# A change to a kernel

A Trainium2 kernel in raw Bass. Each change is traced through the code before it is run; then its result is given, and at the end why.

## The inputs

From the reference program:

~~~python
D_MODEL = 1024
BATCH = 1
SEQ = 256
DEPTH = 2
CHUNK = 64
CONV_CH = 512
CONV_WIDTH = 3
GLA_HEADS = 4
GLA_DK = 64
GLA_DV = 128
GLA_KW = GLA_HEADS * GLA_DK
GLA_VW = GLA_HEADS * GLA_DV
GATE_RANK = 16
GATE_NORMALIZER = 16.0
GATE_LOG_MIN = -1.0
MIX_WIDTH = CONV_CH + GLA_VW
IN_WIDTH = 3 * CONV_CH + 2 * GLA_KW + 2 * GLA_VW + GATE_RANK
IN_SPLITS = (
    CONV_CH,
    2 * CONV_CH,
    3 * CONV_CH,
    3 * CONV_CH + GLA_KW,
    3 * CONV_CH + 2 * GLA_KW,
    3 * CONV_CH + 2 * GLA_KW + GLA_VW,
    3 * CONV_CH + 2 * GLA_KW + 2 * GLA_VW,
)
D_FF = 2816
N_EXPERTS = 8
TOP_K = 2
D_FF_EXPERT = 2816
N_DENSE = (DEPTH + 1) // 2
N_MOE = DEPTH // 2
DEEPNORM_ALPHA = (2.0 * DEPTH) ** 0.25
DEEPNORM_BETA = (8.0 * DEPTH) ** -0.25
LN_EPS = 1e-5
RMS_EPS = 1e-6
N_A = DEPTH // 2
N_B = DEPTH - N_A
PLE_DIM = 256
FOX_HEADS = 16
FOX_HEAD_DIM = D_MODEL // FOX_HEADS
FOX_IN = 3 * D_MODEL + FOX_HEADS
FOX_GATE_BIAS = 3.0
MLA_HEADS = 16
QK_NOPE_DIM = 128
BLOCK_Q = 128
def setup_inputs(seed=0):
    out = dict(first_inputs(seed))
    for name, value in second_inputs(seed + 1).items():
        if name != "x":
            out[name + "_2"] = value
    return out
def setup_inputs(seed=0):
    import zlib
    import numpy as np
    out = dict(_drawn_inputs(seed))
    spreads = {}
    factors = {'gk_b': 8.0,
     'gla_norm_w': 5.828,
     'ple_b_gate_2': 8.0,
     'fox_b_f_2': 44.576,
     'mla_q_norm_2': 8.0,
     'kv_norm_2': 8.0}
    for name, (base, spread) in spreads.items():
        noise = np.random.default_rng([zlib.crc32(name.encode()), seed]).standard_normal(out[name].shape)
        drawn = base * np.exp(spread * noise) if base else spread * noise
        out[name] = __import__('jax').numpy.asarray(drawn.astype(out[name].dtype))
    for name, factor in factors.items():
        out[name] = (out[name] * factor).astype(out[name].dtype)
    return out
~~~

## The kernel

This version passes the check below. Parts that the changes do not touch are left out, as marked.

~~~python
from contextlib import ExitStack
import numpy as np
# ... lines 3 to 8 stand in the diff
AX = mybir.AxisListType
P = 128
S = 256
T = S // P
D = 1024
KD = D // P
DEPTH = 2
# ... lines 16 to 30 left out
FF = 2816
FU = 256
NU = FF // FU
EXPERTS = 8
# ... lines 35 to 40 left out
NOPE = 128
ROPE = 64
VH = 128
QLORA = 384
# ... lines 45 to 54 stand in the diff
for _name, _w in (("ident", P), ("shift1", P), ("shift2", P), ("cross1", P), ("cross2", P), ("cum", P),
                  ("suffix", P), ("tri", P), ("ones", P), ("causal", P), ("chunks", 2), ("experts", EXPERTS),
                  ("cos", T * ROPE // 2), ("sin", T * ROPE // 2), ("minushalf", T * HEADS)):
# ... lines 58 to 79 left out
    half = ROPE // 2
# ... lines 81 to 86 left out
class Tally:
    DELTA = {
# ... lines 89 to 92 left out
        "tr16": dict(tg=8),
        "gla": dict(g=22, tg=4, w=7, act=8, dve=6, pool=2, acc=1, free=1, src=1),
# ... lines 95 to 137 stand in the diff
    plan = stages()
    tallies = [Tally()]
    for kind, _ in plan:
        tallies.append(tallies[-1].after(kind))
    steps = [(kind, arg, t, plan[max(i - 1, 0)][0]) for i, ((kind, arg), t) in enumerate(zip(plan, tallies))]
    with ExitStack() as ctx:
        def sb(name, cols, dt=F32, rows=P):
            return ctx.enter_context(nc.sbuf_tensor(name, [rows, cols], dt))
        def sem(name):
            return ctx.enter_context(nc.semaphore(name))
        G = ctx.enter_context(nc.psum_tensor("G", [P, 2, 512], F32))
        TB = ctx.enter_context(nc.psum_tensor("TB", [P, 2, 512], F32))
        A = ctx.enter_context(nc.psum_tensor("A", [P, 4, 512], F32))
        wide = [sb(f"wide{i}", WSLOT) for i in range(RW)]
        down = [sb(f"down{i}", DSLOT) for i in range(RD)]
        xs = sb("x_tok", T * D)
        x = xs[:, :].rearrange("p (t c) -> p t c", t=T)
        lnp = sb("ln_params", 2 * D)
        con = sb("con", NCONST)
# ... lines 157 to 167 stand in the diff
        ident, ones = C("ident"), C("ones")
        def area(at, *shape):
            size = 1
            for s in shape:
                size *= s
            v = arena[:, at:at + size]
            if len(shape) == 2:
                v = v.rearrange("p (a b) -> p a b", a=shape[0])
            if len(shape) == 3:
                v = v.rearrange("p (a b c) -> p a b c", a=shape[0], b=shape[1])
            return v
        uT = area(0, 16, S)
        src = area(4096, T, D)
# ... lines 181 to 189 left out
        mod = area(BIG, 6, D)
        proj = area(BIG + 6144, T, 3088)
        convw = area(BIG + 12320, WIDTH, CONV)
        gnw = area(BIG + 13856, DV)
        glowT = area(BIG + 13984, S)
# ... lines 195 to 202 stand in the diff
        qrT = area(BIG + 12288, MLA_H // 2, S)
        cq = area(BIG, T, QLORA)
# ... lines 205 to 226 left out
        hid = hbuf[:, :].rearrange("p (b t f) -> p b t f", b=2, t=T)
        hidT = hT[:, :].rearrange("p (b f s) -> p b f s", b=2, f=2)
        sgt = sg[:, :].rearrange("p (t f) -> p t f", t=T)
# ... lines 230 to 247 left out
        route = small[:, 200:216].rearrange("p (t e) -> p t e", t=T)
        rtmp = small[:, 216:232].rearrange("p (t e) -> p t e", t=T)
        condB = area(4096, KD, P)
        g_done = sem("g_done")
        g_read = sem("g_read")
        t_done = sem("t_done")
        t_evac = sem("t_evac")
        acc_done = sem("acc_done")
        acc_free = sem("acc_free")
        down_used = sem("down_used")
        act_ready = sem("act_ready")
# ... lines 259 to 262 left out
        act_step = sem("act_step")
        wide_full = [sem(f"wide_full{i}") for i in range(RW)]
        down_full = [sem(f"down_full{i}") for i in range(RD)]
        s_con = sem("con_loaded")
        s_x = sem("x_loaded")
        s_c = sem("c_loaded")
        s_rout = sem("router_loaded")
        s_ada = sem("ada_bias_loaded")
        s_gla = sem("gla_params_loaded")
        s_ln = sem("ln_params_loaded")
# ... lines 273 to 281 stand in the diff
            if arg == "dense":
                return I["ffn_w_gate"][0], I["ffn_w_up"][0], I["ffn_w_down"][0]
# ... lines 284 to 288 left out
        def _(sp):
            released = []
            state_w = {"w": 0}
            def wait_slot():
                w = state_w["w"]
                if w >= RW:
                    s, v = released[w - RW]
                    sp.wait_ge(s, v)
            def fill(view_k, kt, cols, freed_by):
                wait_slot()
                w = state_w["w"]
                dst = wide[w % RW][:, 0:kt * cols].rearrange("p (k c) -> p k c", k=kt)
                cut = (kt + 1) // 2
                for a, b in ((0, cut), (cut, kt)):
                    sp.dma_start(dst[:, a:b], view_k[:, a:b]).then_inc(wide_full[w % RW], 16)
                released.append(freed_by)
# ... lines 305 to 316 stand in the diff
                    v = kview(I["ada_w"][arg])
                    for c in range(12):
# ... lines 319 to 324 left out
                elif kind in ("out1", "out2"):
                    name, i = arg
                    w_ap = {"w_out": I["w_out"], "fox": I["fox_w_o_2"], "mla": I["mla_w_o_2"]}[name][i]
                    v, kt = kview(w_ap), (KD if kind == "out1" else 2 * KD)
                    cols = WSLOT // kt
                    for c in range(D // cols):
# ... lines 331 to 372 stand in the diff
                    v = kview(I["fox_w_in_2"][0])
                    for c in range(6):
# ... lines 375 to 377 left out
                elif kind == "mla":
                    fill(kview(I["mla_w_dq_2"][0]), KD, QLORA, (g_done, n.g + 2))
                    v = I["mla_w_uq_2"][0].rearrange("(k p) h d -> p k (h d)", p=P)
                    cols = 4 * (NOPE + ROPE)
# ... lines 382 to 395 left out
        def _(pe):
            def open_g(g):
                if not isinstance(g, int) or g >= 2:
                    pe.wait_ge(g_read, g - 1)
            def open_t(tg):
                if not isinstance(tg, int) or tg >= 2:
                    pe.wait_ge(t_evac, tg - 1)
# ... lines 403 to 406 left out
            def mm(o, lhsT, rhs, start, stop):
                return nc.tensor.matmul(o, lhsT, rhs, start=start, stop=stop, skip_group_check=True)
            def tok(t):
                return slice(t * P, (t + 1) * P)
            def project(g, t, aT, kt, rhs_of, cols):
                open_g(g)
                for k in range(kt):
                    last = mm(G[:, g % 2, 0:cols], aT[:, k, tok(t)], rhs_of(k), k == 0, k == kt - 1)
                return last.then_inc(g_done, 1)
# ... lines 416 to 425 left out
            def attention(n, g0, tg0, act0, heads, rows, scores_of, vcols, free0):
                todo = [(t, h) for t in range(T) for h in range(heads)]
                per_t = len(todo) // T
                for i in range(len(todo) + 2):
# ... lines 430 to 437 left out
                    if i >= 2:
                        t, h = todo[i - 2]
                        pe.wait_ge(t_evac, tg0 + i - 1)
                        if i == 2:
                            pe.wait_ge(acc_free, free0)
                        if vcols == VH and t and h == 0:
                            pe.wait_ge(acc_free, free0 + 1)
# ... lines 445 to 449 left out
                            v = fv
                        for b in range(t + 1):
# ... lines 452 to 505 stand in the diff
                    if arg == 0:
                        pe.wait_ge(dve_ready, 1)
                    else:
                        pe.wait_ge(cond_again, 1)
                    for c in range(12):
                        g = n.g + c
                        wide_ready(n.w + c)
                        open_g(g)
                        wv = slot(n.w + c, KD, 512)
# ... lines 515 to 523 stand in the diff
                elif kind == "gla":
                    pe.wait_ge(t_evac, n.tg)
                    for c in range(6):
                        wide_ready(n.w + c)
                        wv = slot(n.w + c, KD, 512)
# ... lines 529 to 605 left out
                elif kind in ("out1", "out2"):
                    pe.wait_ge(t_evac, n.tg)
                    pe.wait_ge(acc_free, n.free)
                    kt = KD if kind == "out1" else 2 * KD
                    cols = WSLOT // kt
                    for c in range(D // cols):
                        wide_ready(n.w + c)
                        wv = slot(n.w + c, kt, cols)
                        half, at = divmod(c * cols, 512)
                        for t in range(T):
                            for k in range(kt):
                                last = mm(A[:, 2 * t + half, at:at + cols], uT[:, k, tok(t)], wv[:, k, :],
                                          k == 0, k == kt - 1)
# ... lines 619 to 634 stand in the diff
                    wv = slot(n.w, KD, KVLORA + ROPE)
                    for t in range(T):
# ... lines 637 to 640 left out
                elif kind == "fox":
                    pe.wait_ge(t_evac, n.tg)
                    for c in range(4):
                        wide_ready(n.w + c)
                        wv = slot(n.w + c, KD, 512)
# ... lines 646 to 746 left out
        def _(act):
# ... lines 748 to 751 left out
            def link(ins):
                step[0] += 1
                ins.then_inc(act_step, 1)
                act.wait_ge(act_step, step[0])
# ... lines 756 to 763 left out
            def sum_squares(g, t, h, cols, junk, signal):
                ins = nc.scalar.activation(junk, G[:, g % 2, h * cols:(h + 1) * cols], ACT.Square,
                                           accum_out=ssq[:, t, h:h + 1])
                if signal:
                    ins.then_inc(act_ready, 1)
            def attention(n, g0, tg0, act0):
                for i in range(33):
                    if i < 32:
                        t, h = divmod(i, 16)
                        act.wait_ge(g_read, g0 + i + 1)
                        nc.scalar.activation(probs[:, i % 2, 0:P * (t + 1)], scores[:, i % 2, 0:P * (t + 1)], ACT.Exp,
                                             bias=nmax[:, i % 2:i % 2 + 1], accum_out=rsum[:, t, h:h + 1]) \
                            .then_inc(act_ready, 1)
# ... lines 777 to 805 stand in the diff
                elif kind == "gla":
                    evac(n.tg, glowT[0:RANK, :], S, RANK)
# ... lines 808 to 811 left out
                    for t in range(T):
                        g = n.g + 16 + t
                        act.wait_ge(g_done, g + 1)
                        nc.scalar.activation(e3[:, t, 0:2 * KW], G[:, g % 2, 0:2 * KW], ACT.Exp)
                        nc.scalar.activation(e3[:, t, 2 * KW:3 * KW], G[:, g % 2, 0:KW], ACT.Exp, scale=-1.0) \
                            .then_inc(act_ready, 1)
                    evac(n.tg + 2, gqT)
                    evac(n.tg + 3, gkT)
                    for t in range(T):
                        act.wait_ge(g_read, n.g + 16)
                        nc.scalar.activation(proj[:, t, C_H:C_H + VW], proj[:, t, C_G:C_G + VW], ACT.Silu) \
                            .then_inc(act_ready, 1)
                    for t in range(T):
                        g = n.g + 20 + t
                        act.wait_ge(g_done, g + 1)
# ... lines 827 to 835 stand in the diff
                elif kind == "kvdown":
                    for t in range(T):
                        act.wait_ge(g_done, n.g + t + 1)
# ... lines 839 to 861 left out
        def _(pool):
# ... lines 863 to 897 left out
            for kind, arg, n, _ in steps:
# ... lines 899 to 901 left out
                    root(n.dve, 1)
                elif kind == "ln":
# ... lines 904 to 918 stand in the diff
            V = nc.vector
            step = [0]
            def link(ins):
                step[0] += 1
                ins.then_inc(dve_step, 1)
                dve.wait_ge(dve_step, step[0])
            def copy_out(g, dst, cols, scale=None):
                dve.wait_ge(g_done, g + 1)
                if scale is None:
                    V.tensor_copy(flat(dst), G[:, g % 2, 0:cols]).then_inc(g_read, 1)
# ... lines 929 to 968 left out
            def weighted(n, t, fox):
                dve.wait_ge(acc_done, n.acc + (1 if fox or t == 0 else 2))
                dve.wait_ge(act_ready, n.act + 2 + 16 * (t + 1))
                if fox:
                    link(V.reciprocal(rinv[:, :, :], rsum[:, :, :]))
                    for b in range(4):
                        tt, half = divmod(b, 2)
# ... lines 976 to 979 left out
                    last.then_inc(acc_free, 1)
                    dve.wait_ge(acc_free, n.free + 1)
                else:
                    link(V.reciprocal(rinv[:, t, :], rsum[:, t, :]))
                    for b in range(4):
                        last = V.tensor_tensor(
                            src2[:, t, b * 512:(b + 1) * 512].rearrange("p (h d) -> p h d", h=4),
                            A[:, b, :].rearrange("p (h d) -> p h d", h=4),
# ... lines 988 to 1010 stand in the diff
                    dve.wait_ge(act_ready, 1)
                    V.tensor_copy(condB, condT.unsqueeze(2).to_broadcast([P, KD, P])).then_inc(dve_ready, 1)
                    dve.wait_ge(s_x, 16)
                elif kind == "ada":
                    if arg:
                        V.tensor_copy(condB, condT.unsqueeze(2).to_broadcast([P, KD, P])).then_inc(cond_again, 1)
                    dve.wait_ge(s_ada, 16 * (arg + 1))
                    for c in range(12):
                        g = n.g + c
                        dst = mod[:, c // 2, (c % 2) * 512:(c % 2 + 1) * 512]
# ... lines 1021 to 1029 left out
                elif kind == "gla":
# ... lines 1031 to 1087 left out
                    for t in range(T):
# ... lines 1089 to 1094 left out
                        last.then_inc(g_read, 1)
                        dve.wait_ge(g_read, g + 1)
                        last = V.tensor_tensor(y, y, proj[:, t, C_H:C_H + VW], ALU.mult)
# ... lines 1098 to 1109 stand in the diff
                            if how == "mod":
                                link(V.scalar_tensor_tensor(out=delta, in0=mod[:, which, :], scalar=1.0, in1=acc,
                                                            op0=ALU.add, op1=ALU.mult))
                            else:
                                dve.wait_ge(act_ready, n.act - 1 + t)
# ... lines 1115 to 1126 left out
                    V.tensor_copy(nmax[0:1, 0:1], mv[0:1, 0, 0:1]).then_inc(acc_free, 1)
                    dve.wait_ge(s_ln, 32 * (n.ln + 1))
                    for t in range(T):
# ... lines 1130 to 1133 left out
                        last = V.scalar_tensor_tensor(out=xt, in0=xt, scalar=rstd[:, t, 0:1], in1=lnp[:, D:2 * D],
                                                      op0=ALU.mult, op1=ALU.add)
# ... lines 1136 to 1144 stand in the diff
                    dve.wait_ge(g_read, n.g + 2)
                    for t in range(T):
# ... lines 1147 to 1151 left out
                    dve.wait_ge(act_ready, n.act + 1)
# ... lines 1153 to 1253 left out
~~~

## The check

Each version is built for the chip and then run in the instruction-level simulator with its race detector on. The run must end, and the outputs must be finite and agree with the reference within bounds. A version can fail by a data race, a semaphore race, a deadlock, NaN or inf, wrong values, a read of memory that it has not written, or a refusal by the build. The simulator fills memory that was never written with NaN and refuses most reads of bytes that still belong to an earlier tile.

## Change 1, to the kernel above

~~~diff
--- before.py
+++ after.py
@@ -3,6 +3,7 @@
 import concourse.bass as bass
 from concourse import mybir
 F32 = mybir.dt.float32
+F32R = mybir.dt.float32r
 U32 = mybir.dt.uint32
 ALU = mybir.AluOpType
 ACT = mybir.ActivationFunctionType
@@ -45,10 +46,11 @@
 KVLORA = 256
 THETA = 10000.0
 MASKED = -1e30
-RW = 4
+RW = 2
 RD = 2
 WSLOT = 4096
 DSLOT = 2048
+PAIR = 2 * NU
 NEED_WIDE = 32
 CONST_COLS = {}
 _col = 0
@@ -95,43 +97,43 @@
         "out1": dict(w=2, acc=2),
         "out2": dict(w=4, acc=4),
         "ln": dict(dve=2, pool=2, free=1, src=1, ln=1),
-        "ffn": dict(g=2 * NU, tg=NU, w=NU, d=NU, act=2 * NU),
-        "moe": dict(g=2 * NU * EXPERTS, tg=NU * EXPERTS, w=NU * EXPERTS, d=NU * EXPERTS, act=2 * NU * EXPERTS),
+        "trs8": dict(tg=4, act=4),
+        "ffn": dict(g=2 * NU, tg=NU, w=NU, d=NU, act=3 * NU, lo=6 * NU),
+        "moe": dict(g=2 * NU * EXPERTS, tg=NU * EXPERTS, w=NU * EXPERTS, d=NU * EXPERTS, act=3 * NU * EXPERTS,
+                    lo=6 * NU * EXPERTS, free=EXPERTS),
         "router": dict(g=2, act=1, dve=1),
         "kvdown": dict(g=2, tg=2, w=1, act=2, dve=3, pool=2),
         "fox": dict(g=24 + 32, tg=1 + 32, w=7, act=2 + 32, dve=2, acc=1, free=1, src=1),
         "mla": dict(g=2 + 24 + 24 + 32, tg=2 + 4 + 32, w=7, act=2 + 32, dve=3, pool=2, acc=2, free=2, src=1),
         "ple": dict(g=4, tg=1, w=3, act=2, acc=1),
     }
-    FIELDS = ("g", "tg", "w", "d", "act", "dve", "pool", "acc", "free", "src", "ln")
     def __init__(self):
         self.g = self.tg = self.w = self.d = self.act = self.dve = 0
-        self.pool = self.acc = self.free = self.src = self.ln = 0
+        self.pool = self.acc = self.free = self.src = self.ln = self.lo = 0
     def after(self, kind):
         new = Tally()
-        e = dict(self.DELTA[kind])
-        new.g, new.tg = self.g + e.pop("g", 0), self.tg + e.pop("tg", 0)
-        new.w, new.d = self.w + e.pop("w", 0), self.d + e.pop("d", 0)
-        new.act, new.dve = self.act + e.pop("act", 0), self.dve + e.pop("dve", 0)
-        new.pool, new.acc = self.pool + e.pop("pool", 0), self.acc + e.pop("acc", 0)
-        new.free, new.src = self.free + e.pop("free", 0), self.src + e.pop("src", 0)
-        new.ln = self.ln + e.pop("ln", 0)
+        e = self.DELTA[kind]
+        new.g, new.tg = self.g + e.get("g", 0), self.tg + e.get("tg", 0)
+        new.w, new.d = self.w + e.get("w", 0), self.d + e.get("d", 0)
+        new.act, new.dve = self.act + e.get("act", 0), self.dve + e.get("dve", 0)
+        new.pool, new.acc = self.pool + e.get("pool", 0), self.acc + e.get("acc", 0)
+        new.free, new.src = self.free + e.get("free", 0), self.src + e.get("src", 0)
+        new.ln, new.lo = self.ln + e.get("ln", 0), self.lo + e.get("lo", 0)
         return new
 def stages():
     plan = [("start", 0)]
     for l in range(DEPTH):
         plan += [("ada", l), ("mod", 0), ("tr8", "src"), ("gla", l), ("tr8", "src"), ("out1", ("w_out", l)),
-                 ("ln", ("mod", 2)), ("mod", 3), ("tr8", "src")]
+                 ("ln", ("mod", 2)), ("mod", 3), ("trs8", "src")]
         plan += [("ffn", "dense")] if l % 2 == 0 else [("router", 0), ("moe", 0)]
         plan += [("ln", ("mod", 5))]
     for i in range(DEPTH):
-        plan += [("tr8", "x")]
         if i:
-            plan += [("kvdown", 0)]
-        plan += [("ffn", ("ffn1", i)), ("ln", ("half", 0)), ("tr8", "x")]
+            plan += [("tr8", "x"), ("kvdown", 0)]
+        plan += [("trs8", "x"), ("ffn", ("ffn1", i)), ("ln", ("half", 0)), ("tr8", "x")]
         plan += [("mla", 0), ("tr16", "src"), ("out2", ("mla", 0))] if i else \
                 [("fox", 0), ("tr8", "src"), ("out1", ("fox", 0))]
-        plan += [("ln", ("plain", 0)), ("tr8", "x"), ("ffn", ("ffn2", i)), ("ln", ("half", 0)),
+        plan += [("ln", ("plain", 0)), ("trs8", "x"), ("ffn", ("ffn2", i)), ("ln", ("half", 0)),
                  ("tr8", "x"), ("ple", i), ("ln", ("gate", 0))]
     return plan
 def build(nc, I, out):
@@ -157,11 +159,23 @@
         sg = sb("silu_gate", T * FU)
         hbuf = sb("hidden", 2 * T * FU)
         hT = sb("hidden_T", 2 * 2 * S)
+        hT_at = nc.sbuf_base - 4 * 4 * S
         small = sb("small", 256)
         idx8 = sb("expert_idx", T * 8, U32)
         routw = sb("router_w", KD * EXPERTS)
         BIG = 2 * 4096
-        arena = sb("arena", BIG + 15360)
+        ARENA = BIG + 15360 + 768
+        arena = sb("arena", ARENA)
+        arena_at = nc.sbuf_base - 4 * ARENA
+        def split_tensor(name, cols, at):
+            return nc.alloc_sbuf_tensor_at(name, [P, cols], F32R, offset=at)
+        uh = split_tensor("u_hi", KD * S, arena_at)
+        ul = split_tensor("u_lo", KD * S, arena_at + 4 * 2048)
+        hth = split_tensor("hidden_hi", 2 * S, hT_at)
+        htl = split_tensor("hidden_lo", 2 * S, hT_at + 4 * 2 * S)
+        piece_at = [arena_at + 4 * (BIG + 1024 * j) for j in (0, 1, 2, 3, 4, 6, 7, 8, 9, 10, 11, 12)]
+        w_hi = [split_tensor(f"w_hi{j}", 1024, piece_at[2 * j]) for j in range(6)]
+        w_lo = [split_tensor(f"w_lo{j}", 1024, piece_at[2 * j + 1]) for j in range(6)]
         def C(name):
             a, b = CONST_COLS[name]
             return con[:, a:b]
@@ -195,8 +209,9 @@
         gkw2 = area(BIG + 14240, KW)
         gkb = area(BIG + 14496, KW)
         cqT = area(2048, 3, S)
-        ckvT = area(2816, 2, S)
-        krT = area(3328, S)
+        ckvT = area(BIG + 15360, 2, S)
+        krT = area(BIG + 15872, S)
+        moe_sum = area(BIG + 13312, T, D)
         qnT = area(BIG, MLA_H, S)
         knT = area(BIG + 4096, MLA_H, S)
         vtok = area(BIG + 8192, T, 2 * D)
@@ -273,9 +288,31 @@
         s_attn = sem("attn_params_loaded")
         s_ple = sem("ple_params_loaded")
         s_out = sem("out_stored")
+        hi_ready = sem("hi_ready")
+        lo_ready = sem("lo_ready")
+        up_used = sem("up_used")
+        down0_used = sem("down0_used")
         cond_again = sem("cond_again")
         def ring_count(base, n, depth, need):
             return base * (need // depth) + need * (n // depth + 1)
+        def up_pieces(c, j):
+            if isinstance(c, int) and c == 0:
+                return j + 1
+            return c * 6 + (j - 1)
+        def down_pieces(c, f, units):
+            if isinstance(c, int) and c == units - 1:
+                return 6 * units - 1 + f
+            return c * 6 + (9 + f)
+        def roll(eng, units, step):
+            step(0, 0)
+            step(1, 1)
+            with eng.Fori(0, (units - 3) // 2) as i:
+                for j in (2, 3):
+                    step(j, i * 2 + j)
+            step(units - 1, units - 1)
+        def straight(eng, units, step):
+            for c in range(units):
+                step(c, c)
         def flat(ap):
             return {2: lambda a: a, 3: lambda a: a.rearrange("p a b -> p (a b)")}[len(ap.shape)](ap)
         def swiglu(arg):
@@ -305,12 +342,13 @@
                 state_w["w"] = w + 1
             def kview(w_ap):
                 return w_ap.rearrange("(k p) c -> p k c", p=P)
-            def unit(slot, dslot, gate, up, dn, at):
+            def load_up(slot, gate, up, at):
                 gv = wide[slot][:, :].rearrange("p (k h f) -> p k h f", k=KD, h=2)
                 sp.dma_start(gv[:, :, 0], kview(gate)[:, :, bass.ds(at, FU)]).then_inc(wide_full[slot], 16)
                 sp.dma_start(gv[:, :, 1], kview(up)[:, :, bass.ds(at, FU)]).then_inc(wide_full[slot], 16)
-                return (down[dslot][:, :].rearrange("p (f c) -> p f c", f=2),
-                        dn[bass.ds(at, FU), :].rearrange("(f p) c -> p f c", p=P))
+            def load_down(dslot, dn, at):
+                sp.dma_start(down[dslot][:, :].rearrange("p (f c) -> p f c", f=2),
+                             dn[bass.ds(at, FU), :].rearrange("(f p) c -> p f c", p=P)).then_inc(down_full[dslot], 16)
             sp.dma_start(con[:, :], I["con"]).then_inc(s_con, 16)
             for kind, arg, n, _ in steps:
                 if kind == "ada":
@@ -331,42 +369,52 @@
                         fill(v[:, :, c * cols:(c + 1) * cols], kt, cols, (acc_done, n.acc + c + 1))
                 elif kind == "ffn":
                     gate, up, dn = swiglu(arg)
-                    def ffn_unit(j, c):
-                        dst, dsrc = unit((n.w + j) % RW, (n.d + j) % RD, gate, up, dn, c * FU)
-                        sp.wait_ge(down_used, n.d - RD + 1 + c) if n.d or j >= RD else None
-                        sp.dma_start(dst, dsrc).then_inc(down_full[(n.d + j) % RD], 16)
-                    peel = NU % RW
-                    for c in range(peel):
-                        wait_slot()
-                        ffn_unit(c, c)
-                        released.append((g_done, n.g + 2 * c + 2))
-                        state_w["w"] += 1
-                    wait_slot()
-                    with sp.Fori(0, NU // RW) as i:
-                        for j in range(RW):
-                            sp.wait_ge(g_done, i * (2 * RW) + (n.g + 2 * (peel + j - RW + 1)))
-                            ffn_unit(peel + j, i * RW + (peel + j))
-                    for c in range(peel, NU):
-                        released.append((g_done, n.g + 2 * c + 2))
-                    state_w["w"] += NU - peel
+                    def step_in(j, c):
+                        if j >= RW:
+                            sp.wait_ge(lo_ready, up_pieces(c - RW, 3) + n.lo)
+                        load_up((n.w + j) % RW, gate, up, c * FU)
+                        if j:
+                            down_in(j - 1, c - 1)
+                    def down_in(j, c):
+                        if j >= RD:
+                            sp.wait_ge(lo_ready, down_pieces(c - RD, 1, NU) + n.lo)
+                        load_down((n.d + j) % RD, dn, c * FU)
+                    for c in range(3):
+                        if c < RW:
+                            wait_slot()
+                            state_w["w"] += 1
+                            released.append((lo_ready, n.lo + up_pieces(c, 3)))
+                        step_in(c, c)
+                    with sp.Fori(0, (NU - 3) // 2) as i:
+                        for j in (3, 4):
+                            step_in(j, i * 2 + j)
+                    down_in(NU - 1, NU - 1)
+                    for c in range(RW, NU):
+                        released.append((lo_ready, n.lo + up_pieces(c, 3)))
+                    state_w["w"] += NU - RW
                 elif kind == "moe":
                     gates, ups, dns = I["moe_w_gate"][0], I["moe_w_up"][0], I["moe_w_down"][0]
-                    def moe_unit(e, at, u):
-                        dst, dsrc = unit((n.w + e) % RW, (n.d + e) % RD, gates[e], ups[e], dns[e], at)
-                        sp.wait_ge(down_used, u + (n.d - RD + 1))
-                        sp.dma_start(dst, dsrc).then_inc(down_full[(n.d + e) % RD], 16)
-                    for e in range(EXPERTS):
+                    for _ in range(RW):
                         wait_slot()
-                        moe_unit(e, 0, e)
-                        released.append((g_done, n.g + 2 * e + 2))
                         state_w["w"] += 1
-                    with sp.Fori(1, NU) as i:
-                        for e in range(EXPERTS):
-                            sp.wait_ge(g_done, i * (2 * EXPERTS) + (n.g + 2 * (e - RW + 1)))
-                            moe_unit(e, i * FU, i * EXPERTS + e)
-                    for u in range(EXPERTS, NU * EXPERTS):
-                        released.append((g_done, n.g + 2 * u + 2))
-                    state_w["w"] += (NU - 1) * EXPERTS
+                        released.append(None)
+                    with sp.Fori(0, EXPERTS // 2) as i:
+                        lo0 = i * (6 * PAIR) + n.lo
+                        for c in range(PAIR):
+                            sp.wait_ge(lo_ready, lo0 + up_pieces(c - RW, 3) if c >= RW else lo0)
+                            gate = gates[bass.ds(i * 2 + c // NU, 1)].rearrange("e d f -> (e d) f")
+                            up = ups[bass.ds(i * 2 + c // NU, 1)].rearrange("e d f -> (e d) f")
+                            load_up((n.w + c) % RW, gate, up, (c % NU) * FU)
+                            for b in ([c - 1] if c else []) + ([c] if c == PAIR - 1 else []):
+                                if b >= RD:
+                                    sp.wait_ge(lo_ready, lo0 + down_pieces(b - RD, 1, PAIR))
+                                dn = dns[bass.ds(i * 2 + b // NU, 1)].rearrange("e d f -> (e d) f")
+                                load_down((n.d + b) % RD, dn, (b % NU) * FU)
+                    for c in range(RW, NU * EXPERTS):
+                        in_last = c - (EXPERTS // 2 - 1) * PAIR
+                        released.append((lo_ready, n.lo + (EXPERTS // 2 - 1) * 6 * PAIR + up_pieces(in_last, 3))
+                                        if in_last >= 0 else None)
+                    state_w["w"] += NU * EXPERTS - RW
                 elif kind == "kvdown":
                     fill(kview(I["kv_w_down_2"]), KD, KVLORA + ROPE, (g_done, n.g + 2))
                 elif kind == "fox":
@@ -452,54 +500,61 @@
                             last = mm(o, pbT[:, i % 2, b, :], v[:, b, h * vcols:(h + 1) * vcols], b == 0, b == t)
                         if (i - 2) % per_t == per_t - 1 and (vcols == VH or t == T - 1):
                             last.then_inc(acc_done, 1)
-            def up_half(g, w, t, sl):
-                open_g(g)
-                wv = wide[sl][:, :].rearrange("p (k c) -> p k c", k=KD)
-                for k in range(KD):
-                    last = mm(G[:, t, :], uT[:, k, tok(t)], wv[:, k, :], k == 0, k == KD - 1)
-                last.then_inc(g_done, 1)
-            def turn_hidden(tg, par, g_after):
-                pe.wait_ge(g_read, g_after)
-                open_t(tg)
-                for f in range(2):
-                    for t in range(T):
-                        last = nc.tensor.transpose(TB[:, par, f * S + t * P:f * S + (t + 1) * P],
-                                                   hid[:, par, t, tok(f)], ident)
-                last.then_inc(t_done, 1)
-            def down_half(tg, par, dsl, full, first, final):
-                pe.wait_ge(t_evac, tg + 1)
-                pe.wait_ge(down_full[dsl], full)
-                dv = down[dsl][:, :].rearrange("p (f c) -> p f c", f=2)
-                for t in range(T):
+            uhv = uh[:, :].rearrange("p (k s) -> p k s", k=KD)
+            ulv = ul[:, :].rearrange("p (k s) -> p k s", k=KD)
+            hthv = hth[:, :].rearrange("p (f s) -> p f s", f=2)
+            htlv = htl[:, :].rearrange("p (f s) -> p f s", f=2)
+            def mm3(o, a_hi, a_lo, b_hi, b_lo, start, stop):
+                mm(o, a_hi, b_hi, start, False)
+                mm(o, a_hi, b_lo, False, False)
+                return mm(o, a_lo, b_hi, False, stop)
+            def run(n, units, walk, past, first_of, last_of, fresh_acc):
+                def up(j, c):
+                    for q in range(4):
+                        pe.wait_ge(lo_ready, past * 6 + up_pieces(c, q) + n.lo)
+                        if q == 0:
+                            open_g((c + past) * 2 + (n.g + 1))
+                        hi = w_hi[q][:, :].rearrange("p (k c) -> p k c", k=2)
+                        lo = w_lo[q][:, :].rearrange("p (k c) -> p k c", k=2)
+                        for kk in range(2):
+                            k = 2 * q + kk
+                            for t in range(T):
+                                last = mm3(G[:, t, :], uhv[:, k, tok(t)], ulv[:, k, tok(t)], hi[:, kk, :], lo[:, kk, :],
+                                           k == 0, k == KD - 1)
+                                if k == KD - 1:
+                                    last.then_inc(g_done, 1)
+                        if q < 3:
+                            last.then_inc(up_used, 1)
+                def down_product(j, c):
+                    if j in first_of:
+                        pe.wait_ge(acc_free, fresh_acc(j))
                     for f in range(2):
-                        for half in range(2):
-                            last = mm(A[:, 2 * t + half, :], hidT[:, par, f, tok(t)],
-                                      dv[:, f, half * 512:(half + 1) * 512], first and f == 0, final and f == 1)
-                last.then_inc(down_used, 1)
-            def ffn(n, total, body, peel):
-                def up_and_down(j, c, first):
-                    wr = n.w + j
-                    base = (c - j)
-                    pe.wait_ge(wide_full[wr % RW], ring_count(base, wr, RW, NEED_WIDE))
-                    up_half(c * 2 + n.g, wr, 0, wr % RW)
-                    if not first:
-                        turn_hidden(c + (n.tg - 1), (n.tg + j - 1) % 2, c * 2 + n.g)
-                    up_half(c * 2 + (n.g + 1), wr, 1, wr % RW)
-                    if not first:
-                        down_at(j - 1, c - 1, isinstance(c, int) and c == 1, False)
-                def down_at(j, c, opening, final):
-                    d = n.d + j
-                    down_half(c + n.tg, (n.tg + j) % 2, d % RD, ring_count(c - j, d, RD, 16), opening, final)
-                assert n.g % 2 == 0
-                for c in range(peel):
-                    if c == 1:
-                        pe.wait_ge(acc_free, n.free)
-                    up_and_down(c, c, c == 0)
-                with pe.Fori(0, (total - peel) // body) as i:
-                    for j in range(body):
-                        up_and_down(peel + j, i * body + (peel + j), False)
-                turn_hidden(n.tg + total - 1, (n.tg + total - 1) % 2, n.g + 2 * total)
-                down_at(total - 1, total - 1, False, True)
+                        pe.wait_ge(lo_ready, past * 6 + down_pieces(c, f, units) + n.lo)
+                        hi, lo = w_hi[4 + f], w_lo[4 + f]
+                        for t in range(T):
+                            for half in range(2):
+                                cols = slice(half * 512, half * 512 + 512)
+                                last = mm3(A[:, 2 * t + half, :], hthv[:, f, tok(t)], htlv[:, f, tok(t)],
+                                           hi[:, cols], lo[:, cols], j in first_of and f == 0, j in last_of and f == 1)
+                        last.then_inc(down_used if f else down0_used, 1)
+                def turn(j, c):
+                    tg = (c + past) + n.tg
+                    pe.wait_ge(g_read, (c + past) * 2 + (n.g + 2))
+                    open_t(tg)
+                    for f in range(2):
+                        for t in range(T):
+                            last = nc.tensor.transpose(TB[:, (n.tg + j) % 2, f * S + t * P:f * S + (t + 1) * P],
+                                                       hid[:, 0, t, tok(f)], ident)
+                    last.then_inc(t_done, 1)
+                def step(j, c):
+                    up(j, c)
+                    if j:
+                        pe.wait_ge(t_evac, (c + past) + n.tg)
+                        down_product(j - 1, c - 1)
+                    turn(j, c)
+                walk(pe, units, step)
+                pe.wait_ge(t_evac, past + (n.tg + units))
+                down_product(units - 1, units - 1)
             pe.wait_ge(s_con, 16)
             for kind, arg, n, before in steps:
                 if kind == "ada":
@@ -515,9 +570,11 @@
                         for k in range(KD):
                             last = mm(G[:, g % 2, :], condB[:, k, :], wv[:, k, :], k == 0, k == KD - 1)
                         last.then_inc(g_done, 1)
-                elif kind in ("tr8", "tr16"):
+                elif kind in ("tr8", "tr16", "trs8"):
                     pe.wait_ge(src_ready, n.src)
-                    kt = int(kind[2:])
+                    if kind == "trs8":
+                        pe.wait_ge(t_evac, n.tg)
+                    kt = 16 if kind == "tr16" else 8
                     view = x if arg == "x" else (src if kt == 8 else src2)
                     for j in range(kt // 2):
                         transposes(n.tg + j, [view[:, t, tok(2 * j + k)] for k in range(2) for t in range(T)])
@@ -619,16 +676,24 @@
                         last.then_inc(acc_done, 1)
                 elif kind == "ffn":
                     pe.wait_ge(t_evac, n.tg)
-                    ffn(n, NU, RW, NU % RW)
+                    run(n, NU, roll, 0, (0,), (NU - 1,), lambda j: n.free)
                 elif kind == "moe":
                     pe.wait_ge(t_evac, n.tg)
-                    ffn(n, NU * EXPERTS, EXPERTS, EXPERTS)
+                    with pe.Fori(0, EXPERTS // 2) as i:
+                        run(n, PAIR, straight, i * PAIR, (0, NU), (NU - 1, PAIR - 1),
+                            lambda j: i * 2 + (n.free + j // NU))
                 elif kind == "router":
                     pe.wait_ge(t_evac, n.tg)
                     pe.wait_ge(s_rout, 16)
                     rv = routw[:, :].rearrange("p (k e) -> p k e", k=KD)
                     for t in range(T):
-                        project(n.g + t, t, uT, KD, lambda k: rv[:, k, :], EXPERTS)
+                        g = n.g + t
+                        open_g(g)
+                        for k in range(KD):
+                            mm(G[:, g % 2, 0:EXPERTS], uhv[:, k, tok(t)].bitcast(F32), rv[:, k, :], k == 0, False)
+                            last = mm(G[:, g % 2, 0:EXPERTS], ulv[:, k, tok(t)].bitcast(F32), rv[:, k, :],
+                                      False, k == KD - 1)
+                        last.then_inc(g_done, 1)
                 elif kind == "kvdown":
                     pe.wait_ge(t_evac, n.tg)
                     wide_ready(n.w)
@@ -777,29 +842,53 @@
                     if i >= 1:
                         t = (i - 1) // 16
                         evac(tg0 + i - 1, pbT[:, (i - 1) % 2, 0:t + 1, :], P * (t + 1))
-            def ffn(n, total, body, peel):
-                def silu(c2, t):
-                    act.wait_ge(g_done, c2 + (n.g + t + 1))
-                    nc.scalar.activation(sgt[:, t, :], G[:, t, 0:FU], ACT.Silu).then_inc(act_ready, 1)
-                def turn(c, par):
-                    act.wait_ge(t_done, c + (n.tg + 1))
-                    nc.scalar.activation(hidT[:, par].rearrange("p f s -> p (f s)"), TB[:, par, :], ACT.Copy) \
-                        .then_inc(t_evac, 1)
-                def unit(j, c, first):
-                    silu(c * 2, 0)
-                    if not first:
-                        turn(c - 1, (n.tg + j - 1) % 2)
-                    silu(c * 2, 1)
-                for c in range(peel):
-                    unit(c, c, c == 0)
-                with act.Fori(0, (total - peel) // body) as i:
-                    for j in range(body):
-                        unit(peel + j, i * body + (peel + j), False)
-                turn(total - 1, (n.tg + total - 1) % 2)
+            def run(n, units, walk, past):
+                def piece(j, c, q):
+                    if q < 4:
+                        w = n.w + j
+                        act.wait_ge(wide_full[w % RW], ring_count((c - j) + past, w, RW, NEED_WIDE))
+                        raw = wide[w % RW][:, q * 1024:(q + 1) * 1024]
+                        if q < 3:
+                            act.wait_ge(up_used, (c + past) * 3 + (3 * n.d - 2 + q)) if j or n.d else None
+                        else:
+                            act.wait_ge(g_done, (c + past) * 2 + n.g)
+                    else:
+                        d = n.d + j
+                        act.wait_ge(down_full[d % RD], ring_count((c - j) + past, d, RD, 16))
+                        raw = down[d % RD][:, (q - 4) * 1024:(q - 3) * 1024]
+                        if n.d or j:
+                            act.wait_ge(down_used if q == 5 else down0_used, (c + past) + n.d)
+                    nc.scalar.activation(w_hi[q][:, :], raw, ACT.Copy).then_inc(hi_ready, 1)
+                def step(j, c):
+                    if j == 0:
+                        piece(0, c, 0)
+                        piece(0, c, 1)
+                    piece(j, c, 2)
+                    piece(j, c, 3)
+                    if j:
+                        piece(j - 1, c - 1, 4)
+                        piece(j - 1, c - 1, 5)
+                    if j < units - 1:
+                        piece(j + 1, c + 1, 0)
+                        piece(j + 1, c + 1, 1)
+                    for t in range(T):
+                        act.wait_ge(g_done, (c + past) * 2 + (n.g + t + 1))
+                        nc.scalar.activation(sgt[:, t, :], G[:, t, 0:FU], ACT.Silu).then_inc(act_ready, 1)
+                    act.wait_ge(t_done, (c + past) + (n.tg + 1))
+                    nc.scalar.activation(hth[:, :], TB[:, (n.tg + j) % 2, :], ACT.Copy).then_inc(act_ready, 1)
+                walk(act, units, step)
+                piece(units - 1, units - 1, 4)
+                piece(units - 1, units - 1, 5)
             for kind, arg, n, before in steps:
                 if kind == "start":
                     act.wait_ge(s_c, 16)
                     nc.scalar.activation(condT, cT, ACT.Silu).then_inc(act_ready, 1)
+                elif kind == "trs8":
+                    for j in range(4):
+                        tg = n.tg + j
+                        act.wait_ge(t_done, tg + 1)
+                        nc.scalar.activation(uh[:, j * 512:(j + 1) * 512], TB[:, tg % 2, :], ACT.Copy) \
+                            .then_inc(act_ready, 1)
                 elif kind in ("tr8", "tr16"):
                     for j in range(int(kind[2:]) // 2):
                         evac(n.tg + j, uT[:, 2 * j:2 * j + 2, :])
@@ -827,9 +916,10 @@
                         for h in range(HEADS):
                             sum_squares(g, t, h, DV, hbuf[:, t * VW + h * DV:t * VW + (h + 1) * DV], h == HEADS - 1)
                 elif kind == "ffn":
-                    ffn(n, NU, RW, NU % RW)
+                    run(n, NU, roll, 0)
                 elif kind == "moe":
-                    ffn(n, NU * EXPERTS, EXPERTS, EXPERTS)
+                    with act.Fori(0, EXPERTS // 2) as i:
+                        run(n, PAIR, straight, i * PAIR)
                 elif kind == "router":
                     act.wait_ge(dve_ready, n.dve + 1)
                     nc.scalar.activation(e2, gap, ACT.Exp).then_inc(act_ready, 1)
@@ -904,15 +994,14 @@
                     root(n.dve, 1)
                     pool.wait_ge(src_ready, n.src + 1)
                     load_ln(n.ln + 1)
-                    if n.ln == 0:
+                    if n.ln == 1:
                         load_gla(1)
-                    if n.ln == 1:
                         load_ada(1)
                     if n.ln == 2 * DEPTH - 1:
                         pool.dma_start(qnw, bc(I["mla_q_norm_2"][0])).then_inc(s_attn, 16)
                         pool.dma_start(kvnw, bc(I["kv_norm_2"])).then_inc(s_attn, 16)
                         pool.dma_start(bfrow[0:1, :], I["fox_b_f_2"]).then_inc(s_attn, 16)
-                    if arg[0] == "plain":
+                    if n.ln >= 2 * DEPTH and n.ln % 4 == 2:
                         load_ple((n.ln - 2 * DEPTH) // 4)
         @block.vector
         def _(dve):
@@ -988,23 +1077,53 @@
                             rinv[:, t, b * 4:b * 4 + 4].unsqueeze(2).to_broadcast([P, 4, VH]), ALU.mult)
                     last.then_inc(acc_free, 1)
                     dve.wait_ge(acc_free, n.free + 1 + t)
-            def ffn(n, total, body, peel, weighted_units):
-                def unit(j, c):
-                    par = (n.tg + j) % 2
-                    for t in range(T):
-                        dve.wait_ge(act_ready, c * 2 + (n.act + t + 1))
-                        if weighted_units:
-                            ins = V.scalar_tensor_tensor(out=hid[:, par, t, :], in0=sgt[:, t, :],
-                                                         scalar=route[:, t, j % EXPERTS:j % EXPERTS + 1],
+            def run(n, units, walk, past, route_of, drain_after, drained):
+                def piece(j, c, q):
+                    if q < 4:
+                        raw = wide[(n.w + j) % RW][:, q * 1024:(q + 1) * 1024]
+                        count = up_pieces(c, q)
+                    else:
+                        raw = down[(n.d + j) % RD][:, (q - 4) * 1024:(q - 3) * 1024]
+                        count = down_pieces(c, q - 4, units)
+                    dve.wait_ge(hi_ready, past * 6 + count + n.lo)
+                    V.tensor_tensor(w_lo[q][:, :], raw, w_hi[q][:, :].bitcast(F32), ALU.subtract).then_inc(lo_ready, 1)
+                def step(j, c):
+                    if j == 0:
+                        piece(0, c, 0)
+                        piece(0, c, 1)
+                    piece(j, c, 2)
+                    piece(j, c, 3)
+                    if j:
+                        piece(j - 1, c - 1, 4)
+                        piece(j - 1, c - 1, 5)
+                    if j < units - 1:
+                        piece(j + 1, c + 1, 0)
+                        piece(j + 1, c + 1, 1)
+                    for t in range(T):
+                        dve.wait_ge(act_ready, (c + past) * 3 + (n.act + t + 1))
+                        if route_of:
+                            ins = V.scalar_tensor_tensor(out=hid[:, 0, t, :], in0=sgt[:, t, :], scalar=route_of(j, t),
                                                          in1=G[:, t, FU:2 * FU], op0=ALU.mult, op1=ALU.mult)
                         else:
-                            ins = V.tensor_tensor(hid[:, par, t, :], sgt[:, t, :], G[:, t, FU:2 * FU], ALU.mult)
+                            ins = V.tensor_tensor(hid[:, 0, t, :], sgt[:, t, :], G[:, t, FU:2 * FU], ALU.mult)
                         ins.then_inc(g_read, 1)
-                for c in range(peel):
-                    unit(c, c)
-                with dve.Fori(0, (total - peel) // body) as i:
-                    for j in range(body):
-                        unit(peel + j, i * body + (peel + j))
+                    dve.wait_ge(act_ready, (c + past) * 3 + (n.act + 3))
+                    V.tensor_tensor(htl[:, :], TB[:, (n.tg + j) % 2, :], hth[:, :].bitcast(F32), ALU.subtract) \
+                        .then_inc(t_evac, 1)
+                    if j - 1 in drain_after:
+                        drain(j - 1, c - 1)
+                def drain(j, c):
+                    dve.wait_ge(down_used, (c + past) + (n.d + 1))
+                    dve.wait_ge(acc_free, drained(j))
+                    for t in range(T):
+                        acc = A[:, 2 * t:2 * t + 2, :].rearrange("p h c -> p (h c)")
+                        last = V.tensor_tensor(moe_sum[:, t, :], moe_sum[:, t, :], acc, ALU.add)
+                    last.then_inc(acc_free, 1)
+                walk(dve, units, step)
+                piece(units - 1, units - 1, 4)
+                piece(units - 1, units - 1, 5)
+                if units - 1 in drain_after:
+                    drain(units - 1, units - 1)
             for kind, arg, n, before in steps:
                 if kind == "start":
                     dve.wait_ge(s_con, 16)
@@ -1098,12 +1217,16 @@
                     last.then_inc(src_ready, 1)
                 elif kind == "ln":
                     how, which = arg
-                    if before == "ffn" or before == "moe":
+                    if before == "moe":
+                        dve.wait_ge(acc_free, n.free)
+                    elif before == "ffn":
                         dve.wait_ge(down_used, n.d)
                     else:
                         dve.wait_ge(acc_done, n.acc)
                     for t in range(T):
                         acc = A[:, 2 * t:2 * t + 2, :].rearrange("p h c -> p (h c)")
+                        if before == "moe":
+                            acc = moe_sum[:, t, :]
                         xt = x[:, t, :]
                         if how in ("mod", "gate"):
                             delta = src[:, t, :]
@@ -1136,9 +1259,17 @@
                     last.then_inc(src_ready, 1)
                     dve.wait_ge(src_ready, n.src + 1)
                 elif kind == "ffn":
-                    ffn(n, NU, RW, NU % RW, False)
+                    run(n, NU, roll, 0, None, (), None)
                 elif kind == "moe":
-                    ffn(n, NU * EXPERTS, EXPERTS, EXPERTS, True)
+                    link(V.memset(moe_sum, 0.0))
+                    with dve.Fori(0, EXPERTS // 2) as i:
+                        run(n, PAIR, straight, i * PAIR, lambda j, t: route[:, t, bass.ds(i * 2 + j // NU, 1)],
+                            (NU - 1, PAIR - 1), lambda j: i * 2 + (n.free + j // NU))
+                elif kind == "trs8":
+                    for j in range(4):
+                        dve.wait_ge(act_ready, n.act + j + 1)
+                        V.tensor_tensor(ul[:, j * 512:(j + 1) * 512], TB[:, (n.tg + j) % 2, :],
+                                        uh[:, j * 512:(j + 1) * 512].bitcast(F32), ALU.subtract).then_inc(t_evac, 1)
                 elif kind == "router":
                     for t in range(T):
                         copy_out(n.g + t, logit[:, t, :], EXPERTS)
~~~

### Trace

1. The diff in order.
   - `F32R` is added. `RW` goes from 4 to 2, and `PAIR` = 22.
   - Tally gains `trs8`, `lo`, `act=3*NU` and MoE `free=8`. The plan uses `trs8` before each ffn or router.
   - F32R tensors `uh`, `ul`, `hth`, `htl`, `w_hi` and `w_lo` alias the arena and `hT`. `ckvT` and `krT` move, and `moe_sum` is new.
   - Semaphores `hi_ready`, `lo_ready`, `up_used` and `down0_used` are new, with count helpers and `roll`/`straight`.
   - SP loads, the PE, ACT and DVE `run` bodies, the router products and `trs8` evacuation change.
   - Pool loads move, and `ln` after MoE reads `moe_sum`.

2. Addresses. `ARENA` = 8192+15360+768 = 24320 words, and `arena_at` subtracts 4·24320 just after its allocation. `hT` has 1024 words and `hT_at` subtracts 4096 bytes, so `hth` and `htl` (512 words each) fit it exactly. `uh` covers 0..2047 and `ul` 2048..4095. Pieces cover BIG+0..5119 and BIG+6144..13311, `moe_sum` 13312..15359, `ckvT` 15360..15871, `krT` 15872..16127, where the arena ends. The arena grows by 3072 bytes and two removed wide slots free 32768. Space closes.

3. Is live arena data overwritten? Skipped piece 5 is `mod[5]`, read by `("mod", 5)` after the ffn. `mod[2]`, `mod[3]` and `mod[4]` are read earlier, before `src_ready` and hence before `trs8`'s `t_done`, which ACT awaits before its first piece. Layer 1 GLA parameters now load at `n.ln == 1`, after the ffn. `load_ple` fires at ln 6 and 10, giving (6-4)//4 = 0 and 1, after ffn2. `ckvT` lies above every piece and survives ffn1. The addresses of `qnw`, `kvnw` and `bfrow` are left out.

4. `trs8`. ACT writes `uh` after `t_done` and increments `act_ready`. DVE waits `n.act + j + 1`, subtracts into `ul`, and increments `t_evac`. ACT and DVE therefore read a TB bank in turn. Can ACT's and DVE's `t_evac` increments mix? PE waits `t_evac, n.tg` before `trs8`, and `n.tg + units` before the last down product, so each change of incrementer is fenced.

5. Piece counts. ACT and DVE walk unit 0 pieces 0..3 (1..4), unit 1 pieces 0,1 (5,6), then 2,3 (7,8), down 0 (9,10), unit 2 pieces 0,1 (11,12). `up_pieces(1,0)` = 5, `down_pieces(0,0)` = 9 and `up_pieces(2,0)` = 11 match. Middle, unit 5: piece 3 is 32, down 4 is 33 and 34; formulas give the same. Last, unit 10: piece 3 is 62, down 9 is 63 and 64, down 10 is 65 and 66. The total is 6·11. `roll` covers 0, 1, four trips of two (2..9), then 10.

6. SP loads. Unit 2 waits `lo_ready` 4, unit 3 waits 8, down 2 waits 10, unit 10 waits `up_pieces(8,3)` = 50. DVE reads raw bytes after ACT, so this frees both readers. First-two down loads have no own wait, yet `wait_slot` follows a release by an intervening stage's PE product, after the previous ffn. For MoE every trip starts at `lo0`, all earlier pieces done. `ring_count` adds 22·16 = 352 per wide slot per trip, equal to 11·32; down adds 22·8 = 176, equal to 11·16. The `None` releases sit at positions never looked up after MoE, because only the last two are.

7. Piece reuse. `up_used` for unit u, piece q needs 3u-2+q: unit 1 piece 0 needs 1, piece 2 needs 3; MoE starts with 3·11-2+q = 31+q. Piece 3 waits `g_done` of both earlier groups, and pieces 4 and 5 wait u on `down0_used` and `down_used`. PE awaited `lo_ready`, so DVE's read of the old hi piece is also over. All close.

8. Can it deadlock? PE step 0 needs pieces 1..4, which need only loads 0. ACT's pieces of unit 1 need `up_used` 1 and 2 from PE unit 0. Silu needs `g_done`, DVE makes `hid`, PE turns, ACT and DVE write `hth` and `htl`. PE step 1 asks pieces 5..8, then down 9,10 and `t_evac`; ACT issues them in that order. PE down 0 precedes turn 1, so ACT's next `hth` write waits for its readers. Unit 10 asks no successor piece. No cycle appears. Whether a left-out stage holds more than two wide slots cannot be seen; the printed releases are per fill in use order.

9. `hid`, `sgt`, G. Only `hid[:, 0]` is used; DVE rewrites it after `act_ready` for `hth`, which follows the transpose. `open_g` with 2c+n.g+1 waits for g_read 2c+n.g, so ACT's next silu follows DVE's read of `sgt`. G[:,0] and G[:,1] are separate banks, so interleaved groups keep their own bits, as the Trainium skill's PSUM page describes zero regions. The four A groups also have one bank each.

10. MoE sums. PE waits `acc_free` n.free for expert 0 and n.free+1 at j = 11. DVE drains unit 10 at the end of step 11, after `down_used` 11; PE issued down 10 before turn 11, so DVE can reach it. Down 11 in step 12 waits for the drain. The last trip (i = 3) drains at n.free+6 and n.free+7, ending at n.free+8 = the tally. Each drain waits for the previous one, giving the same-engine read after write a semaphore, one of the cures that the Trainium skill's VectorE page names; the memset is linked. `ln` waits for the final total.

11. Operands. Hi and lo are both written under F32R names by ACT and DVE, and both matmul operands in `mm3` are F32R. The router bitcasts hi and lo to F32 against F32 weights. Each subtraction has at most one PSUM input. Three products omit only lo·lo, so the error is small. `act_ready` per unit is 3, matching `3*NU`.

12. Weighing. No printed line yields a fault. The riskiest new access is ACT's overwrite of a hi piece under live PE and DVE reads, closed by `act.wait_ge(up_used, ...)` after PE's `lo_ready` wait. What remains is the unseen parameter addresses and how other stages use two slots. The forecast is a pass.

Verdict before the run: it passes the check (chance of passing: 77 in 100).

### Result

The version failed with a data race.

~~~text
RaceCondition: Single-core race (core 0)
WRITE(down1) without proper synchronization with prior op READ(down1) which is DVE instruction #1140, but this WRITE is only synchronized with DVE instructions through #1139. The current op is SDMA packets on HWDGE queue of SP (qSPDynamicHW) engines 0,1,2,3,4,5,6,7,8,9,10,11,12,13,14,15 (#386 on engine 0).
Prior Instruction I-12532 : DVE TensorTensor wait:S[hi_ready]>=R[DVE_tmp_12529] out=[dt.float32r@w_lo4_63_set:[[1024, 128], [1, 1024]]] in=[dt.float32@down1_set:[[2048, 128], [1, 1024]], dt.float32@w_hi4_57_set:[[1024, 128], [1, 1024]]] op=AluOpType.subtract  update:S[lo_ready]++1
Current Instruction I-644 :  SP DMACopy out=[dt.float32@down1_set:[[2048, 128], [1024, 2], [1, 1024]]] in=[dt.float32@in_ffn1_w_out_2_set:[[1024, 128], [131072, 2], [1, 1024]]] queue=qSPDynamicHW mode=Copy oob_is_err=True cce_op=AluOpType.bypass single_packet=False ant_dge_precooked=True  update:S[down_full1]+=16
~~~

## Trying a fix

The message sets an ffn1 down load into `down1` against a DVE subtraction that reads `down1` for `w_lo4`. The first ffn1 follows the MoE with no fill between, and its `n.d` is 11+88 = 99, so down load 0 takes slot 1. MoE unit j = 20 of the last trip used that slot last; its down pieces are counts 129 and 130 of 132. `down_in(0, 0)` has no wait. The second `wait_slot` before it only reaches `up_pieces(21, 3)` = 128, one subtraction short, as #1139 against #1140. The change dropped the old `down_used` wait, and step 6 wrongly assumed an intervening stage. A repair must order the opening down loads after the previous user's last raw reads. `lo_ready` at `n.lo` counts exactly those, DVE reading after ACT. The MoE branch already waits for `lo0`.

~~~diff
--- before.py
+++ after.py
@@ -379,4 +379,6 @@
                         if j >= RD:
                             sp.wait_ge(lo_ready, down_pieces(c - RD, 1, NU) + n.lo)
+                        elif n.lo:
+                            sp.wait_ge(lo_ready, n.lo)
                         load_down((n.d + j) % RD, dn, c * FU)
                     for c in range(3):
~~~

With `n.lo` reached, every DVE and ACT read of both down slots from the MoE is over, and ACT's `down_full` waits for those loads have passed. The earlier stage needs none of the loads behind the new wait, so no cycle arises; the dense ffn has `n.lo` = 0 and skips it. The main risk is a second fault hidden so far, such as attention parameters, loaded at ln 3 to addresses left out, lying under the weight pieces. Chance of passing: 77 in 100.

The patched version passed the check.

The pass bears out the cause, and no second fault showed in the simulator; the patched version was not run on a chip. The patch cures the fault. The text before the run calls the old wait one subtraction short; it was two short, since both 129 and 130 read the slot, and the message names only the first. The patch orders slightly more than it must: in the first ffn1, down load 0 fills slot 1, whose last readers end at count 592, yet it waits for 594. For j = 1 the wait adds nothing, since `step_in(2, 2)` already waited for `n.lo` + 4. No other printed place needs mending.

## Why change 1 failed

The deciding rule is from the Trainium skill's overview: engines run independently and synchronize only through semaphores. A slot that other engines read may be refilled by a DMA only when a wait orders the refill after those engines' last reads. Before the change, `down_used` at `n.d - RD + 1 + c` gave that for each stage's first down loads.

A chip would be exposed too: the load can overwrite expert weights still to be split. No run on a chip shows whether it does.

The trace in hindsight. Step 6 went wrong: "First-two down loads have no own wait, yet `wait_slot` follows a release by an intervening stage's PE product, after the previous ffn." That was assumed for every ffn. `stages()` ends layer 1 with `("moe", 0)` and `("ln", ("mod", 5))`, then at i = 0 adds `("trs8", "x")` and the ffn, and none of the stages between fills a wide slot. Setting `up_pieces(21, 3)` beside `down_pieces(20, 1, 22)` would have shown the gap.

The diff also removed `sp.wait_ge(down_used, n.d - RD + 1 + c) if n.d or j >= RD else None`; step 6 never weighed that loss. Step 12's "No printed line yields a fault" falls with it.

To carry over. When a change replaces a ring's release wait, check the first fills of each stage against the last readers of the same slots, in whichever earlier stage of the plan they stand. A wait on another ring's slot covers them only if reaching its count implies that those readers have finished.
